# A change to a kernel

A Trainium2 kernel in Tile. Each change is traced through the code before it is run; then its result is given, and at the end why.

## The inputs

From the reference program:

~~~python
D_MODEL = 2048
BATCH = 1
SEQ = 256
DEPTH = 2
CHUNK = 64
EPS = 1e-6
D_POOL = D_MODEL // 2
POOL_WINDOWS = (2, 4, 8, 16)
N_POOL_GROUPS = len(POOL_WINDOWS)
POOL_GROUP = D_POOL // N_POOL_GROUPS
D_CONV = D_MODEL // 2
CONV_K = 31
D_AB_IN = D_POOL + 2 * D_CONV
D_SHORT = D_MODEL
SHORT_K = 3
D_FF = 4 * D_MODEL
N_EVEN = (DEPTH + 1) // 2
N_ODD = DEPTH // 2
DEPTH_2 = 1
N_ATT_HEADS = 8
HEAD_DIM = 128
ATT_WIDTH = N_ATT_HEADS * HEAD_DIM
MOBA_BLOCK = 256
MOBA_TOPK = 3
Q_CHUNK = 128
N_SGU_GROUPS = 8
SGU_GROUP_DIM = 128
SGU_WIDTH = N_SGU_GROUPS * SGU_GROUP_DIM
SGU_CHUNK = 128
IN_SPLITS = (ATT_WIDTH, ATT_WIDTH, ATT_WIDTH, ATT_WIDTH,
             SGU_WIDTH, SGU_WIDTH, SGU_WIDTH,
             D_MODEL, D_MODEL)
IN_WIDTH = 4 * ATT_WIDTH + 3 * SGU_WIDTH + 2 * D_MODEL
NEG_INF = -1e30
_drawn_inputs = setup_inputs
def setup_inputs(seed=0):
    out = dict(first_inputs(seed))
    for name, value in second_inputs(seed + 1).items():
        if name != "x":
            out[name + "_2"] = value
    return out
def setup_inputs(seed=0):
    import zlib
    import numpy as np
    out = dict(_drawn_inputs(seed))
    spreads = {}
    factors = {'ffn_pre_g': 2.84,
     'ffn_post_g': 3.299,
     'conv_ln_g': 4.443,
     'conv_ln_b': 5.141,
     'norm_g_2': 8.0,
     'q_norm_g_2': 30.011,
     'k_norm_g_2': 30.722,
     'sgu_norm_g_2': 27.69,
     'b_spatial_2': 5.959}
    for name, (base, spread) in spreads.items():
        noise = np.random.default_rng([zlib.crc32(name.encode()), seed]).standard_normal(out[name].shape)
        drawn = base * np.exp(spread * noise) if base else spread * noise
        out[name] = __import__('jax').numpy.asarray(drawn.astype(out[name].dtype))
    for name, factor in factors.items():
        out[name] = (out[name] * factor).astype(out[name].dtype)
    return out
~~~

## The kernel

This version passes the check below. Parts that the changes do not touch are left out, as marked.

~~~python
from collections import deque
import numpy as np
import concourse.bacc as bacc
import concourse.bass as bass
import concourse.tile as tile
from concourse import mybir
from concourse.bass_utils import run_bass_kernel_spmd
F32 = mybir.dt.float32
F32R = mybir.dt.float32r
AF = mybir.ActivationFunctionType
ALU = mybir.AluOpType
AX = mybir.AxisListType
P = 128
S = 256
D = 2048
KT = D // P
HALF = 1024
EPS = 1e-6
TAPS = 31
NB = 6
NRAW = 4
VG_FIRST = 12
VG_RAW = 3
NTMP = 10
WINDOWS = (2, 4, 8, 16)
NEG = -1e30
def stream():
    out = []
    def fm(arr, units, grouped=False):
        if grouped:
            out.extend(("g4", arr, tuple(units[:4]), i) for i in range(8))
            units = units[4:]
        for u in units:
            out.extend(("fm", arr, u, h) for h in range(2))
    def ffn(l):
        def f1(c):
            fm(f"w1_{l}", [c * 8 + i for i in range(8)], grouped=(c == 0))
        def f2(c):
            out.extend(("w2", f"w2_{l}", c, d) for d in range(16))
        f1(0)
        for c in range(1, 8):
            f1(c)
            f2(c - 1)
        f2(7)
    vg = [8 + b * 8 + j for j in range(8) for b in range(2)]
    fm("ab_in", vg[:VG_FIRST], grouped=True)
    out.extend(("raw", "ab_u", blk, i) for blk in range(2) for i in range(8))
    fm("ab_in", vg[VG_FIRST:16 - VG_RAW])
    out.extend(("raw", "ab_in", u, h) for u in vg[16 - VG_RAW:] for h in range(2))
    out.extend(("pool", "pool", 0, h) for h in range(2))
    for h in range(2):
        out.extend(("fm", "ab_out", d, h) for d in range(16))
    ffn(0)
    fm("sc_in", [b * 16 + j for j in range(16) for b in (1, 2, 0)], grouped=True)
    fm("sc_out", list(range(16)), grouped=True)
    ffn(1)
    for blk in (0, 2, 1, 3, 4, 5, 10, 11):
        out.extend(("as", "in2", blk, i) for i in range(8))
    fm("in2", [32 + j for j in range(8)])
    fm("in2", [24 + j for j in range(8)])
    fm("in2", [48 + j for j in range(8)])
    for d in range(16):
        fm("in2", [56 + d, 72 + d])
        out.extend([("fm1", "pa", d, 0), ("fm1", "pb", d, 0)])
    fm("out2", list(range(16)), grouped=True)
    return out
VEC = {}
def _vec(name, n):
    VEC[name] = (sum(v[1] for v in VEC.values()), n)
# ... lines 70 to 73 left out
NV = sum(v[1] for v in VEC.values())
class Body:
    def __init__(self, tc, aps):
        self.tc, self.nc, self.a = tc, tc.nc, aps
        self.seq = stream()
        self.n = len(self.seq)
        self.cur = self.prepped = self.loaded = 0
        self.raws, self.halves = {}, {}
        self.pending, self.late, self.waiting = [], [], []
        self.hooks, self.bg = deque(), deque()
        self.hold = False
        self.rate = 1
    def dma(self, upto):
        live = [j for j in self.halves if j >= self.cur and self.seq[j][0] == "raw"]
        while self.loaded < min(upto, self.n, min(live + [self.n]) + NRAW):
            t = self.rawp.tile([P, HALF], F32, name="raw", tag="raw")
            for o in range(0, HALF, HALF if self.loaded else HALF // 2):
                sl = slice(o, o + (HALF if self.loaded else HALF // 2))
                self.nc.sync.dma_start(t[:, sl], self.a["w"][self.loaded][:, sl])
            self.raws[self.loaded] = t
            self.loaded += 1
    def prep(self, upto):
        while self.prepped < min(upto, self.n):
            j = self.prepped
            self.dma(j + 1)
            if j not in self.raws:
                break
            raw = self.raws.pop(j)
            self.prepped += 1
            if self.seq[j][0] == "raw":
# ... lines 104 to 106 left out
            h = self.hp.tile([P, HALF], F32R, name="wh", tag="wh")
            l = self.hp.tile([P, HALF], F32R, name="wl", tag="wl")
# ... lines 109 to 113 left out
            if self.cur:
                self.dma(self.prepped + NRAW)
    def flush(self):
        todo, self.pending = self.pending, []
        for f in todo:
            rest = f()
            if callable(rest):
                self.waiting.append(rest)
        if not self.hold:
            todo, self.waiting = self.waiting, []
            for f in todo:
                f()
    def run_late(self):
        todo, self.late = self.late, []
        for f in todo:
            f()
    def take(self, key, n=1):
        for i in range(n):
            assert self.seq[self.cur + i][0] == key[0] and self.seq[self.cur + i][1] == key[1], (
                key, self.seq[self.cur + i])
        if self.hooks:
            self.hooks.popleft()()
        self.flush()
        self.prep(self.cur + NB)
        self.run_late()
        budget = n * self.rate
        while self.bg and budget > 0:
            budget -= self.bg.popleft()() or 0
        got = [self.halves.pop(self.cur + i) for i in range(n)]
        self.cur += n
        return got
    def mm(self, ps, wt, i, xs, k, first, last, wide=True):
        h, l = wt[0][:, i * P:(i + 1) * P], wt[1][:, i * P:(i + 1) * P]
        te = self.nc.tensor
        if wide:
            te.matmul(ps[:, 0:512], h, xs[:, k, 0:512], start=first, stop=False)
            te.matmul(ps[:, 256:512], l, xs[:, k, 0:256], start=False, stop=last)
        else:
            te.matmul(ps[:, 0:256], h, xs[:, k, 0:256], start=first, stop=False)
            te.matmul(ps[:, 0:256], h, xs[:, k, 256:512], start=False, stop=False)
            te.matmul(ps[:, 0:256], l, xs[:, k, 0:256], start=False, stop=last)
    def bank(self, name="ps"):
        return self.psp.tile([P, 512], F32, name=name, tag="ps")
    def unit(self, key, xs, evac, wide=True, nh=2, k0=0):
        got = self.take(key, nh)
        ps = self.bank()
        n = nh * 8
        for k in range(n):
            if key[0] == "raw":
                self.nc.tensor.matmul(ps[:, 0:256], got[k // 8][:, k % 8 * P:(k % 8 + 1) * P], xs[:, k0 + k],
                                      start=k == 0, stop=k == n - 1)
            else:
                self.mm(ps, got[k // 8], k % 8, xs, k0 + k, k == 0, k == n - 1, wide)
        self.pending.append(lambda: evac(ps))
    def group(self, key, fill, evacs, wide=True, first=None):
        xs = self.xs
        if first:
            for k in range(0, KT, 2):
                self.nc.sync.dma_start(self.x[:, k:k + 2], self.a["x"][:, k:k + 2])
                fill(k)
                fill(k + 1)
                if k < 2 * NB:
                    self.prep(k // 2 + 1)
                if k == 6:
                    self.load_consts()
                for e in range(2 if k else 0):
                    first(k - 2 + e)
        ps = [self.bank() for _ in range(4)]
        for i in range(8):
            h, l = self.take(("g4", key[1]))[0]
            for e in range(2):
                k = 2 * i + e
                if not first:
                    fill(k)
                for u in range(4):
                    o = (e * 4 + u) * P
                    self.mm(ps[u], (h[:, o:o + P], l[:, o:o + P]), 0, xs, k, k == 0, k == KT - 1, wide)
            if first and i == 5:
                first(KT)
        for u in range(4):
            self.pending.append(lambda u=u: evacs[u](ps[u]))
    def as_group(self, key, evac, fill=None):
        xs = self.xs
        ps = [self.bank() for _ in range(2)]
        te = self.nc.tensor
        for i in range(8):
            h, l = self.take(key)[0]
            for e in range(2):
                k = 2 * i + e
                if fill:
                    fill(k)
                wh, wl = h[:, e * 512:(e + 1) * 512], l[:, e * 512:(e + 1) * 512]
                for b in range(2):
                    xh = xs[:, k, b * P:(b + 1) * P]
                    xl = xs[:, k, 256 + b * P:256 + (b + 1) * P]
                    te.matmul(ps[b], xh, wh, start=k == 0, stop=False)
                    te.matmul(ps[b], xh, wl, start=False, stop=False)
                    te.matmul(ps[b], xl, wh, start=False, stop=k == KT - 1)
        self.pending.append(lambda: evac(ps))
    def raw_group(self, key, xf, evac):
        ps = [self.bank() for _ in range(2)]
        for i in range(8):
            w = self.take(key)[0]
            for e in range(2):
                k = 2 * i + e
                for b in range(2):
                    self.nc.tensor.matmul(ps[b], xf[:, k, b * P:(b + 1) * P], w[:, e * 512:(e + 1) * 512],
                                          start=k == 0, stop=k == KT - 1)
        self.pending.append(lambda: evac(ps))
    def tmp(self, name="tmp", w=S):
        return self.tp.tile([P, w], F32, name=name, tag="tmp")
    def small(self, n, name="sm"):
        return self.sp.tile([P, n], F32, name=name, tag=f"sm{n}", bufs={1: 2, 2: 14, 8: 16, 16: 6}[n])
    def v(self, name, i, n=1):
        o = VEC[name][0]
        return self.vec[:, o + i:o + i + n]
    def add_halves(self, out, ps):
        t = self.tmp("half")
        self.nc.scalar.activation(t, ps[:, 0:256], AF.Copy)
        self.nc.vector.tensor_tensor(out, ps[:, 256:512], t, ALU.add)
    def split(self, hi, lo, src):
        self.nc.scalar.activation(hi, src, AF.Copy)
        self.late.append(lambda: self.nc.vector.tensor_tensor(lo, src, hi.bitcast(F32), ALU.subtract))
    def stat(self, acc, src, k):
        if k == 0:
            self.nc.scalar.activation(acc, src, AF.Square)
        else:
            q = self.tmp("sq")
            self.nc.scalar.activation(q, src, AF.Square)
            self.nc.vector.tensor_tensor(acc, acc, q, ALU.add)
    def token_sums(self, tiles):
        ps = self.bank("ssq")
        n = len(tiles)
        for i, t in enumerate(tiles):
            for b in range(2):
                self.nc.tensor.matmul(ps[:, b:b + 1], t[:, b * P:(b + 1) * P], self.cst["ones"][:, 0:1],
                                      start=i == 0 and b == 0, stop=i == n - 1 and b == 1)
        return ps[:, 0:2]
    def rsqrt0(self, ssq, n, w):
        ve = self.nc.vector
        a, t, y = self.small(w), self.small(w), self.small(w)
        ve.tensor_scalar(a, ssq, 1.0 / n, EPS, ALU.mult, ALU.add)
        self.nc.scalar.activation(t, a, AF.Sqrt)
        ve.tensor_scalar(a, a, -0.5, None, ALU.mult)
        ve.reciprocal(y, t)
        return y, a
    def newton(self, y, a, out, w):
        ve = self.nc.vector
        u = self.small(w)
        if w == 2:
            for b in range(2):
                ve.tensor_scalar(u[:, b:b + 1], a[:, b:b + 1], y[:, b:b + 1], y[:, b:b + 1], ALU.mult, ALU.mult)
        else:
            ve.tensor_tensor(u, y, y, ALU.mult)
            ve.tensor_tensor(u, u, a, ALU.mult)
        ve.scalar_tensor_tensor(out, u, 1.5, y, ALU.add, ALU.mult)
        return out
    def rsqrt(self, ssq, n, w, out=None):
        y, a = self.rsqrt0(ssq, n, w)
        return self.newton(y, a, self.small(w) if out is None else out, w)
    def rsqrt_bcast(self, ssq, n, fold=None):
        nc, ve = self.nc, self.nc.vector
        if fold is not None:
            f2, s2 = self.small(2), self.small(2)
            ve.tensor_tensor(f2, fold, fold, ALU.mult)
            ve.tensor_tensor(s2, ssq, f2, ALU.mult)
            ssq = s2
        y, a = self.rsqrt0(ssq, n, 2)
        y0 = y
        if fold is not None:
            y0 = self.small(2)
            ve.tensor_tensor(y0, y, fold, ALU.mult)
        dg = self.dgp.tile([P, 512], F32R, name="dg", tag="dg")
        ps = self.bank("bc")
        for b in range(2):
            nc.scalar.activation(dg[:, b * P:(b + 1) * P], self.cst["ident"], AF.Copy, scale=y0[:, b:b + 1])
        nc.tensor.matmul(ps[:, 0:256], self.ones_r, dg[:, 0:256], start=True, stop=False)
        out = self.newton(y, a, self.small(2), 2)
        if fold is not None:
            y1 = self.small(2)
            ve.tensor_tensor(y1, out, fold, ALU.mult)
            out = y1
        for b in range(2):
            ve.scalar_tensor_tensor(dg[:, 256 + b * P:384 + b * P], self.cst["ident"], out[:, b:b + 1],
                                    dg[:, b * P:(b + 1) * P].bitcast(F32), ALU.mult, ALU.subtract)
        nc.tensor.matmul(ps[:, 0:256], self.ones_r, dg[:, 256:512], start=False, stop=True)
        return ps[:, 0:256]
    def bcast(self, col):
        dg = self.tmp("diag")
        for b in range(2):
            self.nc.vector.tensor_scalar(dg[:, b * P:(b + 1) * P], self.cst["ident"], col[:, b:b + 1], None, ALU.mult)
        ps = self.bank("bc")
        self.nc.tensor.matmul(ps[:, 0:256], self.cst["ones"], dg, start=True, stop=True)
        return ps[:, 0:256]
    def warm(self, func):
        d = self.small(1, "warm")
        self.nc.scalar.activation(d, self.one, func)
    def fill_plain(self, g):
        def fill(k):
            hi, lo = self.xs[:, k, 0:256], self.xs[:, k, 256:512]
            self.nc.scalar.activation(hi, self.x[:, k], AF.Copy, scale=g[:, k:k + 1])
            self.nc.vector.scalar_tensor_tensor(lo, self.x[:, k], g[:, k:k + 1], hi.bitcast(F32),
                                                ALU.mult, ALU.subtract)
        return fill
    def fill_post(self, rps, g):
        m, plain = self.m, self.fill_plain(g)
        def fill(k):
            t = self.tmp("upd")
            self.nc.vector.tensor_tensor(t, m[:, k], rps, ALU.mult)
            self.nc.vector.tensor_tensor(self.x[:, k], self.x[:, k], t, ALU.add)
            plain(k)
        return fill
    def prenorm_hooks(self, gap=1):
        acc = self.accp.tile([P, S], F32, name="acc", tag="acc")
        self.hold = True
        def h0():
            for k in range(KT):
                self.stat(acc, self.x[:, k], k)
        def h1():
            ssq = self.token_sums([acc])
            self.rsqrt(ssq, D, 2, out=self.rcol)
        def h2():
            ps = self.bcast(self.rcol)
            self.nc.scalar.activation(self.rbc, ps, AF.Copy)
            self.hold = False
        nop = [lambda: None] * gap
        self.hooks.extend([h0] + nop + [h1] + nop + [h2])
    def m_stat(self, d, g):
        m, gain = self.m, lambda: self.nc.scalar.activation(m[:, d], m[:, d], AF.Copy, scale=g[:, d:d + 1])
        if d == 0:
            self.acc = self.accp.tile([P, S], F32, name="acc", tag="acc")
            self.nc.scalar.activation(self.acc, m[:, d], AF.Square)
            gain()
            return
        q = self.tmp("sq")
        self.nc.scalar.activation(q, m[:, d], AF.Square)
        gain()
        if d == KT - 1:
            self.sq_last = q
            return
        self.late.append(lambda: self.nc.vector.tensor_tensor(self.acc, self.acc, q, ALU.add))
        if d == KT - 3:
            self.warm(AF.Sqrt)
    def end_phase(self, fold=None):
        self.flush()
        self.run_late()
        return self.rsqrt_bcast(self.token_sums([self.acc, self.sq_last]), D, fold)
    def mixer0(self):
        nc, tc, xs, m = self.nc, self.tc, self.xs, self.m
        ve, sc, te = nc.vector, nc.scalar, nc.tensor
        with tc.tile_pool(name="l0", bufs=1) as p, tc.tile_pool(name="l0r", bufs=3) as pr:
            ut = p.tile([P, 2, 1024], F32, name="ut")
            win = p.tile([P, 4, 384], F32, name="win")
            cv = p.tile([P, 8, S], F32, name="cv")
            xp = p.tile([P, 8, 512], F32R, name="xp")
            st = {}
            def ev_u(c):
                def f(ps):
                    for b in range(2):
                        sc.activation(ut[:, b, c * 512:(c + 1) * 512], ps[b], AF.Copy, scale=self.rcol[:, b:b + 1])
                return f
            def pool(j):
                ps = self.bank("pool")
                g = j // 2
                te.matmul(ps[:, 0:256], ut[:, 0, j * P:(j + 1) * P], win[:, g, 0:256], start=True, stop=False)
                te.matmul(ps[:, 128:256], ut[:, 1, j * P:(j + 1) * P], win[:, g, 256:384], start=False, stop=True)
                sc.activation(xp[:, j, 0:256], ps[:, 0:256], AF.Copy)
                ve.tensor_tensor(xp[:, j, 256:512], ps[:, 0:256], xp[:, j, 0:256].bitcast(F32), ALU.subtract)
            def ev_v(j):
                def f(ps):
                    t = pr.tile([P, TAPS - 1 + S], F32, name="vt", tag="vt", bufs=8)
                    st["v", j] = t
                    ve.memset(t[:, 0:TAPS - 1], 0.0)
                    ve.tensor_tensor(t[:, TAPS - 1:], ps[:, 0:256], self.rbc, ALU.mult)
                return f
            def ev_g(j):
                def f(ps):
                    t = st["v", j]
                    s, sg = self.tmp("gs"), self.tmp("sig")
                    ve.tensor_tensor(s, ps[:, 0:256], self.rbc, ALU.mult)
                    sc.activation(sg, s, AF.Sigmoid)
                    self.late.append(lambda: ve.tensor_tensor(t[:, TAPS - 1:], t[:, TAPS - 1:], sg, ALU.mult))
                    if j % 2 == 0:
                        return
                    pair = ((j - 1, st["v", j - 1]), (j, t))
                    self.bg.extend([lambda a=a: tap0(*a) for a in pair])
                    self.bg.extend([lambda k=k, a=a: tap(*a, k) for k in range(1, TAPS) for a in pair])
                    self.bg.extend([lambda a=a: total(a[0]) for a in pair])
                    if j == 7:
                        self.bg.extend(norm)
                return f
            def tap0(j, t):
                ve.tensor_scalar(cv[:, j], t[:, 0:S], self.v("conv_w", j * TAPS), self.v("conv_b", j),
                                 ALU.mult, ALU.add)
                return 1
            def tap(j, t, k):
                ve.scalar_tensor_tensor(cv[:, j], t[:, k:k + S], self.v("conv_w", j * TAPS + k), cv[:, j],
                                        ALU.mult, ALU.add)
                return 1
            def total(j):
                if j == 0:
                    st["ln"] = self.lnp.tile([P, 512], F32, name="ln")
                te.matmul(st["ln"][:, 0:256], self.cst["ones"], cv[:, j], start=j == 0, stop=j == 7)
            def mean():
                st["mean"] = self.accp.tile([P, S], F32, name="mean", tag="lnr")
                sc.activation(st["mean"], st["ln"][:, 0:256], AF.Copy, scale=1.0 / 1024)
                self.warm(AF.Sqrt)
                return 1
            def center(j):
                ve.tensor_tensor(cv[:, j], cv[:, j], st["mean"], ALU.subtract)
                q = st["q", j] = self.tmp("sq")
                sc.activation(q, cv[:, j], AF.Square)
                return 1
            def var(j):
                te.matmul(st["ln"][:, 256:512], self.cst["ones"], st["q", j], start=j == 0, stop=j == 7)
            def ln_rs():
                row = self.sp.tile([1, S], F32, name="row", tag="row", bufs=1)
                sc.activation(row, st["ln"][0:1, 256:512], AF.Copy)
                ps = self.bank("lnv")
                for b in range(2):
                    te.matmul(ps[:, b:b + 1], row[:, b * P:(b + 1) * P], self.cst["ones"][0:1, 0:1],
                              start=b == 0, stop=b == 1)
                st["rb"] = self.accp.tile([P, S], F32, name="lnr", tag="lnr")
                sc.activation(st["rb"], self.rsqrt_bcast(ps[:, 0:2], 1024), AF.Copy)
                self.warm(AF.Silu)
                return 6
            def act(j):
                t, y = self.tmp("ln"), self.tmp("ys")
                ve.tensor_tensor(t, cv[:, j], st["rb"], ALU.mult)
                sc.activation(y, t, AF.Silu, bias=self.v("ln_b", j), scale=self.v("ln_g", j))
                self.split(xs[:, 8 + j, 0:256], xs[:, 8 + j, 256:512], y)
                return 2
            norm = [mean, lambda: center(0)]
            for i in range(1, 8):
                norm += [lambda i=i: center(i), lambda i=i: var(i - 1)]
            norm += [lambda: var(7), ln_rs] + [lambda j=j: act(j) for j in range(8)]
            g = self.v("mix_pre", 0, 16)
            acc = self.accp.tile([P, S], F32, name="acc", tag="acc")
            plain = self.fill_plain(g)
            def stats(k):
                if k == 0:
                    self.warm(AF.Sqrt)
                if k < KT:
                    self.stat(acc, self.x[:, k], k)
                    return
                for k in (KT - 2, KT - 1):
                    self.stat(acc, self.x[:, k], k)
                sc.activation(self.ones_r, self.cst["ones"], AF.Copy)
                self.rsqrt(self.token_sums([acc]), D, 2, out=self.rcol)
                sc.activation(self.rbc, self.bcast(self.rcol), AF.Copy)
                self.warm(AF.Sigmoid)
            key = ("fm", "ab_in")
            raw = ("raw", "ab_in")
            evs = [e(j) for j in range(8) for e in (ev_v, ev_g)]
            self.group(key, plain, evs[:4], wide=False, first=stats)
            self.rate = 3
            for e in evs[4:VG_FIRST]:
                self.unit(key, xs, e, wide=False)
            for k in range(KT):
                sc.activation(m[:, k], self.x[:, k], AF.Copy, scale=g[:, k:k + 1])
            nc.sync.dma_start(win, self.a["win"])
            self.rate = 10
            for c in range(2):
                self.raw_group(("raw", "ab_u"), m, ev_u(c))
            for i, e in enumerate(evs[VG_FIRST:]):
                is_raw = VG_FIRST + i >= 16 - VG_RAW
                self.rate = 8 if is_raw else 3
                self.unit(raw if is_raw else key, m if is_raw else xs, e, wide=False)
            for j in range(8):
                pool(j)
            got = self.take(("pool", "pool"), 2)
            def ev_pool(i, ps):
                t = self.tmp("mix")
                ve.tensor_scalar(t, ps[:, 0:256], self.v("pool_scale", i), None, ALU.mult)
                self.split(xs[:, i, 0:256], xs[:, i, 256:512], t)
            for g in range(4):
                for e in range(2):
                    ps = self.bank()
                    for k in range(2):
                        i = g * 4 + e * 2 + k
                        self.mm(ps, got[i // 8], i % 8, xp, 2 * g + k, k == 0, k == 1, wide=False)
                    self.pending.append(lambda i=2 * g + e, ps=ps: ev_pool(i, ps))
                self.flush()
            self.run_late()
            def ev_a(d):
                return lambda ps: sc.activation(m[:, d], ps[:, 0:256], AF.Copy)
            def ev_b(d):
                def f(ps):
                    ve.tensor_tensor(m[:, d], m[:, d], ps[:, 0:256], ALU.add)
                    self.m_stat(d, self.v("mix_post", 0, 16))
                return f
            self.rate = 4
            for d in range(16):
                self.unit(("fm", "ab_out"), xs, ev_a(d), wide=False, nh=1)
            while self.bg:
                self.bg.popleft()()
                if len(self.late) > 1:
                    self.run_late()
            self.run_late()
            self.rate = 1
            for d in range(16):
                self.unit(("fm", "ab_out"), xs, ev_b(d), wide=False, nh=1, k0=8)
            return self.end_phase()
    def ffn(self, l, rps):
        nc, m = self.nc, self.m
        ve, sc = nc.vector, nc.scalar
        with self.tc.tile_pool(name=f"ffn{l}", bufs=2) as p:
            hid = {}
            def ev1(c, i):
                def f(ps):
                    if i == 0:
                        hid[c] = p.tile([P, 8, 512], F32R, name="hid", tag="hid")
                    s = p.tile([P, S], F32, name="s", tag="s", bufs=10)
                    self.add_halves(s, ps)
                    def rest():
                        a, q = self.tmp("relu"), self.tmp("a2")
                        ve.scalar_tensor_tensor(a, s, 0.0, self.rbc, ALU.max, ALU.mult)
                        sc.activation(q, a, AF.Square)
                        self.split(hid[c][:, i, 0:256], hid[c][:, i, 256:512], q)
                    return rest
                return f
            def f1(c, first=0):
                for i in range(first, 8):
                    self.unit(("fm", f"w1_{l}"), self.xs, ev1(c, i))
            def ev2(c, d):
                def f(ps):
                    if c == 7 and d == 15:
                        ve.tensor_tensor(m[:, d], m[:, d], ps[:, 0:256], ALU.add)
                        return self.m_stat(d, self.v("ffn_post", 16 * l, 16))
                    if c == 0:
                        sc.activation(m[:, d], ps[:, 0:256], AF.Copy)
                    else:
                        ve.tensor_tensor(m[:, d], m[:, d], ps[:, 0:256], ALU.add)
                    ve.tensor_tensor(m[:, d], m[:, d], ps[:, 256:512], ALU.add)
                    if c == 7:
                        self.m_stat(d, self.v("ffn_post", 16 * l, 16))
                return f
            def f2(c):
                for d in range(16):
                    self.unit(("w2", f"w2_{l}"), hid[c], ev2(c, d), nh=1, wide=(c, d) != (7, 15))
            fill = self.fill_post(rps, self.v("ffn_pre", 16 * l, 16))
            self.group(("fm", f"w1_{l}"), fill, [ev1(0, i) for i in range(4)])
            self.prenorm_hooks()
            f1(0, 4)
            for c in range(1, 8):
                f1(c)
                f2(c - 1)
            f2(7)
            return self.end_phase()
    def mixer1(self, rps):
        nc, m, xs = self.nc, self.m, self.xs
        ve, sc = nc.vector, nc.scalar
        with self.tc.tile_pool(name="sc", bufs=4) as p:
            st = {}
            r2 = p.tile([P, S], F32, name="r2", bufs=1)
            def ev_c(j):
                def f(ps):
                    st["c", j] = p.tile([P, S], F32, name="c", tag="c")
                    self.add_halves(st["c", j], ps)
                return f
            def ev_u(j):
                def f(ps):
                    s = p.tile([P, S], F32, name="u", tag="u")
                    self.add_halves(s, ps)
                    ve.tensor_tensor(s, s, st["c", j], ALU.mult)
                    def rest():
                        if j == 0:
                            ve.tensor_tensor(r2, self.rbc, self.rbc, ALU.mult)
                        t = p.tile([P, 2 + S], F32, name="cu", tag="cu")
                        ve.memset(t[:, 0:2], 0.0)
                        ve.tensor_tensor(t[:, 2:], s, r2, ALU.mult)
                        o = st["o", j] = p.tile([P, S], F32, name="co", tag="co")
                        ve.tensor_scalar(o, t[:, 0:S], self.v("sc_w", 3 * j), None, ALU.mult)
                        for k in (1, 2):
                            ve.scalar_tensor_tensor(o, t[:, k:k + S], self.v("sc_w", 3 * j + k), o,
                                                    ALU.mult, ALU.add)
                    return rest
                return f
            def ev_b(j):
                def f(ps):
                    s = p.tile([P, S], F32, name="b", tag="b")
                    self.add_halves(s, ps)
                    return lambda: ve.tensor_tensor(m[:, j], s, st["o", j], ALU.mult)
                return f
# ... lines 598 to 604 left out
            def ev_o(d):
                def f(ps):
                    if d == 15:
                        sc.activation(m[:, d], ps[:, 0:256], AF.Copy)
                    else:
                        self.add_halves(m[:, d], ps)
                    self.m_stat(d, self.v("mix_post", 16, 16))
                return f
# ... lines 613 to 619 left out
    def hybrid(self, rps):
        nc, tc, m, xs, cst = self.nc, self.tc, self.m, self.xs, self.cst
        ve, sc, te = nc.vector, nc.scalar, nc.tensor
        att, su = m[:, 0:8], m[:, 8:16]
        ss8 = lambda: self.small(8)
        scale = 128.0 ** -0.5
        st = {}
        pb = tc.tile_pool(name="b2", bufs=1)
        p0 = pb.__enter__()
        vb = p0.tile([P, 2, 1024], F32, name="vb")
        for i, w in enumerate("qks"):
            nc.sync.dma_start(cst["g" + w], self.a["rows"][i].partition_broadcast(P))
        with tc.tile_pool(name="att", bufs=2) as p:
            qk = {w: p.tile([P, 8, S], F32, name=w, bufs=1) for w in "qk"}
            v = p.tile([P, 2, 1024], F32, name="v", bufs=1)
            def ev_qk(w, c):
                def f(ps):
                    t = [p.tile([P, 512], F32, name="tok", tag="tok", bufs=4) for _ in range(2)]
# ... lines 638 to 640 left out
                    for b in range(2):
                        q = p.tile([P, 512], F32, name="tsq", tag="tsq", bufs=1)
                        sc.activation(q, t[b], AF.Square)
                        ve.tensor_reduce(ss[:, 4 * b:4 * b + 4], q.rearrange("p (h d) -> p h d", h=4),
                                         AX.X, ALU.add)
                    def norm():
                        r8 = self.rcol[:, :, None].to_broadcast([P, 2, 4])
                        halves = lambda a: a.rearrange("p (b h) -> p b h", b=2)
# ... lines 649 to 658 left out
                    def turn(b):
                        pt = self.bank("tr")
                        for h in range(4):
                            te.transpose(pt[:, h * P:(h + 1) * P], t[b][:, h * P:(h + 1) * P], cst["ident"])
                        sc.activation(qk[w][:, 4 * c:4 * c + 4, b * P:(b + 1) * P],
                                      pt.rearrange("p (h t) -> p h t", h=4), AF.Copy)
                        return 1
                    return lambda: self.bg.extend([norm, lambda: 1, lambda: 1, lambda: turn(0), lambda: turn(1)])
                return f
            def ev_tok(dst, c):
                def f(ps):
                    for b in range(2):
                        sc.activation(dst[:, b, c * 512:(c + 1) * 512], ps[b], AF.Copy,
                                      scale=self.rcol[:, b:b + 1])
                return f
            def scores(h):
# ... lines 675 to 677 left out
                t = p.tile([P, 384], F32, name="lg", tag="lg")
# ... lines 679 to 692 left out
            def turn_p(h):
                ps = self.bank("pt")
                for i in range(3):
                    te.transpose(ps[:, i * P:(i + 1) * P], st["p", h][:, i * P:(i + 1) * P], cst["ident"])
                t = st["pt", h] = p.tile([P, 384], F32, name="pt", tag="pt")
                sc.activation(t, ps[:, 0:384], AF.Copy)
                return 1
            def heads_out(h):
                ps = self.bank("o")
                t = st["pt", h]
                te.matmul(ps[:, 0:256], v[:, 0, h * P:(h + 1) * P], t[:, 0:256], start=True, stop=False)
                te.matmul(ps[:, 128:256], v[:, 1, h * P:(h + 1) * P], t[:, 256:384], start=False, stop=True)
                sc.activation(att[:, h], ps[:, 0:256], AF.Copy)
                return 1
# ... lines 707 to 727 left out
        pxa = tc.tile_pool(name="xab", bufs=1)
        px = pxa.__enter__()
        xa = px.tile([P, 8, 512], F32R, name="xa")
        xb = px.tile([P, 8, 512], F32R, name="xb")
        with tc.tile_pool(name="sgu", bufs=1) as p:
            wt = p.tile([P, 8, P], F32, name="wt")
            bs = p.tile([P, 8, P], F32, name="bs")
# ... lines 735 to 738 left out
            ss = p.tile([P, 16], F32, name="ss")
            def gelu_v(b):
                sc.activation(vb[:, b], vb[:, b], AF.Gelu_apprx_tanh)
                return 1
            def ssq_v(b, c):
                q = p.tile([P, 512], F32, name="q", tag="q")
                sc.activation(q, vb[:, b, c * 512:(c + 1) * 512], AF.Square)
                o = 8 * b + 4 * c
                ve.tensor_reduce(ss[:, o:o + 4], q.rearrange("p (h d) -> p h d", h=4), AX.X, ALU.add)
                return 2
            def rs_v():
                st["rs"] = self.rsqrt(ss, 128, 16)
                return 4
            def norm_v(b, g):
                sl = vb[:, b, g * P:(g + 1) * P]
                ve.scalar_tensor_tensor(sl, sl, st["rs"][:, 8 * b + g:8 * b + g + 1], cst["gs"], ALU.mult, ALU.mult)
                return 1
            def spatial(g):
                ps = self.bank("sp")
                for n in range(2):
                    te.matmul(ps[:, n * P:(n + 1) * P], vb[:, n, g * P:(g + 1) * P], wt[:, g],
                              start=n == 0, stop=n == 1)
                t = self.tmp("sp")
                ve.tensor_tensor(t.rearrange("p (n t) -> p n t", n=2),
                                 ps[:, 0:256].rearrange("p (n t) -> p n t", n=2),
                                 bs[:, g, None, :].to_broadcast([P, 2, P]), ALU.add)
                ve.tensor_tensor(su[:, g], su[:, g], t, ALU.mult)
                return 2
# ... lines 767 to 770 left out
            def ev_ub(j):
                def f(ps):
                    s = self.tmp("ub")
                    self.add_halves(s, ps)
                    ve.tensor_tensor(s, s, self.rbc, ALU.mult)
                    sc.activation(su[:, j], s, AF.Gelu_apprx_tanh)
                return f
            def ev_z(src, dst, j):
                def f(ps):
                    s, z = self.tmp("z"), self.tmp("sz")
                    self.add_halves(s, ps)
                    ve.tensor_tensor(s, s, self.rbc, ALU.mult)
                    sc.activation(z, s, AF.Silu)
                    def g():
                        ve.tensor_tensor(z, z, src[:, j], ALU.mult)
                        sc.activation(dst[:, j, 0:256], z, AF.Copy)
                        ve.tensor_tensor(dst[:, j, 256:512], z, dst[:, j, 0:256].bitcast(F32), ALU.subtract)
                    self.late.append(g)
                return f
# ... lines 790 to 802 left out
        with tc.tile_pool(name="gate", bufs=2) as p:
            def ev_gate(w):
                def f(ps):
                    s = self.tmp("g")
                    self.add_halves(s, ps)
                    ve.tensor_tensor(s, s, self.rbc, ALU.mult)
                    z = st["gate", w] = p.tile([P, S], F32, name="gate" + w, tag="gate" + w)
                    sc.activation(z, s, AF.Sigmoid)
                return f
            def ev_proj(w, d):
                def f(ps):
                    s = self.tmp("y")
                    self.add_halves(s, ps)
                    if w == "a":
                        ve.tensor_tensor(m[:, d], s, st["gate", w], ALU.mult)
                    else:
                        ve.tensor_tensor(s, s, st["gate", w], ALU.mult)
                        ve.tensor_tensor(m[:, d], m[:, d], s, ALU.add)
                return f
            for d in range(16):
                self.unit(key, xs, ev_gate("a"))
                self.unit(key, xs, ev_gate("b"))
                self.unit(("fm1", "pa"), xa, ev_proj("a", d), nh=1)
                self.unit(("fm1", "pb"), xb, ev_proj("b", d), nh=1)
            def ev_out(d):
                def f(ps):
                    t = p.tile([P, S], F32, name="res", tag="res", bufs=4)
                    ve.tensor_tensor(t, self.x[:, d], ps[:, 0:256], ALU.add)
                    ve.tensor_tensor(t, t, ps[:, 256:512], ALU.add)
                    nc.sync.dma_start(self.a["out"][:, d], t)
                return f
            self.flush()
            self.run_late()
            key = ("fm", "out2")
            self.group(key, self.fill_split(m), [ev_out(d) for d in range(4)])
            for d in range(4, 16):
                self.unit(key, xs, ev_out(d))
            self.flush()
        pxa.__exit__(None, None, None)
        pb.__exit__(None, None, None)
    def drain(self):
        while self.bg:
            self.bg.popleft()()
        self.run_late()
    def fill_split(self, src):
        def fill(k):
            hi, lo = self.xs[:, k, 0:256], self.xs[:, k, 256:512]
            self.nc.scalar.activation(hi, src[:, k], AF.Copy)
            self.nc.vector.tensor_tensor(lo, src[:, k], hi.bitcast(F32), ALU.subtract)
        return fill
    def load_consts(self):
        nc, a = self.nc, self.a
        nc.sync.dma_start(self.cst_all[:, 0:NSHAPE], a["cst"])
        nc.sync.dma_start(self.vec[:, 32:], a["vec"][:, 32:])
    def build(self):
        nc, tc, a = self.nc, self.tc, self.a
        with tc.tile_pool(name="base", bufs=1) as base, \
                tc.tile_pool(name="raw", bufs=NRAW) as self.rawp, \
                tc.tile_pool(name="wts", bufs=NB) as self.hp, \
                tc.tile_pool(name="tmp", bufs=NTMP) as self.tp, \
                tc.tile_pool(name="small", bufs=4) as self.sp, \
                tc.tile_pool(name="acc", bufs=2) as self.accp, \
                tc.tile_pool(name="dg", bufs=1) as self.dgp, \
                tc.tile_pool(name="ps", bufs=7, space=bass.MemoryType.PSUM) as self.psp, \
                tc.tile_pool(name="ln", bufs=1, space=bass.MemoryType.PSUM) as self.lnp:
            self.x = base.tile([P, KT, S], F32, name="x")
            self.m = base.tile([P, KT, S], F32, name="m")
            self.xs = base.tile([P, KT, 512], F32R, name="xs")
            self.vec = base.tile([P, NV], F32, name="vec")
            self.rbc = base.tile([P, S], F32, name="rbc")
            self.rcol = base.tile([P, 2], F32, name="rcol")
            self.cst_all = cst = base.tile([P, NC], F32, name="cst")
            self.cst = {}
            self.one = base.tile([P, 1], F32, name="one")
            nc.vector.memset(self.one, 1.0)
            self.ones_r = base.tile([P, P], F32R, name="ones_r")
            o = 0
            for name, w in CST:
                self.cst[name] = cst[:, o:o + w]
                o += w
            nc.scalar.dma_start(self.vec[:, 0:32], a["vec"][:, 0:32])
            rps = self.mixer0()
            rps = self.ffn(0, rps)
            rps = self.mixer1(rps)
            rps = self.ffn(1, rps)
            self.hybrid(rps)
CST = (("ident", P), ("ones", P), ("mask", 2 * P), ("gq", P), ("gk", P), ("gs", P))
NC = sum(w for _, w in CST)
NSHAPE = NC - 3 * P
def shape_constants():
    t = np.arange(P)
    mask = np.zeros((P, 2 * P), np.float32)
    mask[:, P:] = np.where(t[None, :] <= t[:, None], 0.0, NEG)
    return np.concatenate([np.eye(P, dtype=np.float32), np.ones((P, P), np.float32), mask], axis=1)
def window_means():
    s, t = np.arange(S)[:, None], np.arange(S)[None, :]
    out = np.empty((P, len(WINDOWS), 384), np.float32)
    for g, w in enumerate(WINDOWS):
        a = np.where((s <= t) & (t - s < w), 1.0 / np.minimum(t + 1, w), 0.0) - (s == t)
        out[:, g, 0:256] = a[0:P]
        out[:, g, 256:384] = a[P:, P:]
    return out
def columns(a):
    return np.asarray(a).reshape(-1, P).T
def weight_stream(i):
    def fm(w):
        kt, n = w.shape[0] // P, w.shape[1] // P
        return w.reshape(kt // 8, 8, P, n, P).transpose(3, 0, 2, 1, 4)
    in2 = i["w_in_2"][0]
    pw = i["pool_w"][0].reshape(2, 2, 2, P, 2, P)
    src = {"ab_in": fm(i["ab_w_in"][0]), "ab_out": fm(i["ab_w_out"][0]),
           "pool": pw.transpose(0, 3, 1, 4, 2, 5)[None],
           "sc_in": fm(i["sc_w_in"][0]), "sc_out": fm(i["sc_w_out"][0]),
           "in2": fm(in2), "pa": fm(i["w_proj_a_2"][0]), "pb": fm(i["w_proj_b_2"][0]),
           "out2": fm(i["w_out_2"][0])}
    by_row = {n: w.reshape(8, 2, P, -1, 512).transpose(3, 0, 2, 1, 4)
              for n, w in (("in2", in2), ("ab_u", i["ab_w_in"][0]))}
    for l in range(2):
        src[f"w1_{l}"] = fm(i["ffn_w1"][l])
        src[f"w2_{l}"] = i["ffn_w2"][l].reshape(8, 8, P, 16, P).transpose(0, 3, 2, 1, 4)
    seq = stream()
    out = np.empty((len(seq), P, HALF), np.float32)
    for j, (kind, name, a, b) in enumerate(seq):
        if kind == "g4":
            for q, u in enumerate(a):
                out[j].reshape(P, 2, 4, P)[:, :, q] = src[name][u, b // 4, :, 2 * (b % 4):2 * (b % 4) + 2]
            continue
# ... lines 930 to 934 left out
    cols = {"mix_pre": columns(i["mix_pre_g"]), "mix_post": columns(i["mix_post_g"]),
            "ffn_pre": columns(i["ffn_pre_g"]), "ffn_post": columns(i["ffn_post_g"]),
            "pool_scale": columns(i["pool_scale"]),
            "conv_w": i["conv_w"][0].reshape(TAPS, 8, P).transpose(2, 1, 0).reshape(P, -1),
            "conv_b": columns(i["conv_b"]), "ln_g": columns(i["conv_ln_g"]), "ln_b": columns(i["conv_ln_b"]),
            "sc_w": i["sc_conv_w"][0].reshape(3, KT, P).transpose(2, 1, 0).reshape(P, -1),
# ... lines 941 to 946 left out
def kernel(**inputs):
    ins = arrays({n: np.asarray(v) for n, v in inputs.items()})
    nc = bacc.Bacc("TRN2", target_bir_lowering=False, num_devices=1)
    aps = {n: nc.dram_tensor(f"{n}_dram", list(v.shape), mybir.dt.from_np(v.dtype), kind="ExternalInput").ap()
           for n, v in ins.items()}
    aps["out"] = nc.dram_tensor("out_dram", [P, KT, S], F32, kind="ExternalOutput").ap()
    with tile.TileContext(nc) as tc:
        Body(tc, aps).build()
    r = run_bass_kernel_spmd(nc, [{f"{n}_dram": v for n, v in ins.items()}], core_ids=[0])
    got = r.results[0]["out_dram"]
    return np.ascontiguousarray(got.transpose(2, 1, 0)).reshape(1, S, D)
~~~

## The check

Each version is built for the chip and then run in the instruction-level simulator with its race detector on. The run must end, and the outputs must be finite and agree with the reference within bounds. A version can fail by a data race, a semaphore race, a deadlock, NaN or inf, wrong values, a read of memory that it has not written, or a refusal by the build. The simulator fills memory that was never written with NaN and refuses most reads of bytes that still belong to an earlier tile. Tile gives a tile its slot at its first write; tiles of one tag take their slots in the order in which the code first writes them, while other ready work may be reordered; a deadlock over slots is found when the kernel is built. The race detector takes semaphore waits and drains, with what follows from them, as order. Queue order serves between TensorE's matmuls and transposes, except in the row-tile case below; on another engine it does not order a compute instruction's write after an earlier compute instruction's read, whatever the distance. It also counts as data races, when nothing orders them, two engines on one PSUM bank and 32-partition quadrant, reads included; two matmuls from different row tiles of one tiling mode into one bank and quadrant; and two Pool instructions in which different Q7 cores both read or both write the same 16 partitions, the cores being counted from each operand's start partition. A wait on an engine's compute instruction covers its earlier compute instructions. Most reads of SBUF or PSUM bytes last written under another tensor's name are refused, padding included.

## Change 1, to the kernel above

~~~diff
--- before.py
+++ after.py
@@ -19,8 +19,9 @@
 TAPS = 31
 NB = 6
 NRAW = 4
-VG_FIRST = 12
-VG_RAW = 3
+VG_FIRST = 16
+VG_RAW = 0
+U_RAW = 1
 NTMP = 10
 WINDOWS = (2, 4, 8, 16)
 NEG = -1e30
@@ -44,7 +45,7 @@
         f2(7)
     vg = [8 + b * 8 + j for j in range(8) for b in range(2)]
     fm("ab_in", vg[:VG_FIRST], grouped=True)
-    out.extend(("raw", "ab_u", blk, i) for blk in range(2) for i in range(8))
+    out.extend(("raw" if blk < U_RAW else "as", "ab_u", blk, i) for blk in range(2) for i in range(8))
     fm("ab_in", vg[VG_FIRST:16 - VG_RAW])
     out.extend(("raw", "ab_in", u, h) for u in vg[16 - VG_RAW:] for h in range(2))
     out.extend(("pool", "pool", 0, h) for h in range(2))
@@ -474,7 +475,10 @@
             nc.sync.dma_start(win, self.a["win"])
             self.rate = 10
             for c in range(2):
-                self.raw_group(("raw", "ab_u"), m, ev_u(c))
+                if c < U_RAW:
+                    self.raw_group(("raw", "ab_u"), m, ev_u(c))
+                else:
+                    self.as_group(("as", "ab_u"), ev_u(c))
             for i, e in enumerate(evs[VG_FIRST:]):
                 is_raw = VG_FIRST + i >= 16 - VG_RAW
                 self.rate = 8 if is_raw else 3
~~~

### Trace

1. The hunks, in order.
   - Constants: VG_FIRST 12→16, VG_RAW 3→0, new U_RAW = 1.
   - `stream()`: the eight "ab_u" entries of blk 1 change kind from "raw" to "as".
   - `mixer0`: for c = 1 the call becomes `as_group(("as", "ab_u"), ev_u(1))`, which touches two "ps" banks, `xs`, and the "wh"/"wl" tags.

2. Stream counts. `vg` has 16 units. `fm("ab_in", vg[:16], grouped=True)` gives 8 g4 entries for four units, then 12 units × 2 = 24 fm entries. Then come 8 raw and 8 as entries. `vg[16:16]` is empty, and `vg[16 - 0:]` = `vg[16:]` is empty too, so no "raw ab_in" entries remain. Pool entries follow.

3. Consumer counts. `self.group` takes 8 g4 entries. `for e in evs[4:VG_FIRST]` runs 12 units with nh = 2, so 24 entries. `raw_group` takes 8 with kind "raw", and `as_group` takes 8 with `self.take(key)`, key ("as", "ab_u"). `evs[16:]` is empty, so the last loop does nothing. The `take` of ("pool", "pool") then meets pool entries. The assert in `take` holds throughout.

4. Does the host pack "as ab_u" in the layout `as_group` reads? `by_row` includes "ab_u", with shape (blk, 8, P, 2, 512). The branch by kind is in the left-out lines 930 to 934. The reads are identical in both groups: `w[:, e * 512:(e + 1) * 512]` in raw and `h[:, e * 512:(e + 1) * 512]` in as. Whether the hidden branch selects by name or kind is not visible; "as" on "in2" uses the same `by_row` dictionary, so a by_row lookup for either kind is consistent with it.

5. Does `prep` treat "as" as a split kind? Its visible test is `if self.seq[j][0] == "raw"`; everything else reaches `h` and `l` tiles. The in2 "as" entries use that path. The middle of `prep` is left out.

6. Operand meaning: does `xs` hold the same as `m`? `m[:, k]` is x·g from `sc.activation(m[:, k], self.x[:, k], AF.Copy, scale=g[:, k:k + 1])`. `fill_plain(g)` writes hi = x·g rounded to F32R and lo = x·g − hi. `as_group` adds xh·wh + xh·wl + xl·wh, leaving out only the lo·lo term. `ev_u` scales by `rcol` per token either way, so the values agree closely.

7. Is `xs` still intact at c = 1? Later writers are `act(j)` to `xs[:, 8 + j, ...]`, run from `bg`, and `ev_pool` to `xs[:, 0..7]`. Formerly all gate and value units that read `xs` preceded `norm`, except that the last three were raw and read `m`. That makes this the place to examine: `norm` is appended when `ev_g(7)` runs, with `evs[15]` now finished before the u groups.

8. Running `bg`. Each pair adds 2 + 60 + 2 = 64 items, of which 62 cost 1 and the totals cost 0. `ev_g(1)` is in the first group, flushed at the first unit's take; `ev_g(3)`, `ev_g(5)`, `ev_g(7)` follow evs 7, 11, 15. The rate is 3 with n = 2, so budget 6 per take. `flush` precedes the `bg` loop. The 12 unit takes spend 72. Cost queued altogether is 4 × 62 = 248 before `norm`.

9. The u groups have n = 1, rate 10, so 10 per take. The 16 takes spend 160. Sum 72 + 160 = 232, under 248 taps. So `norm` has not begun by the last `as_group` take; budget overshoot cannot occur with cost-1 items. `act` therefore has not been traced, and `xs[:, 8:16]` is unchanged through all eight `as_group` steps. The first take of the raw group flushes `ev_g(7)`, so its items are queued in order.

10. Next takes: pool take n = 2, rate now stays 10 rather than 8 or 3, giving 20: total 252. That finishes 248 taps and then `mean` (1), `center(0)` (1), `center(1)` (1), with `var(0)` returning None, `center(2)` (1). `act` is still far off. Then pool uses `xs[:, 0:8]` in `ev_pool` after the last read.

11. But is `ev_u(1)` flushed before `pool(j)` reads `ut`? `as_group` appends its `evac` to `pending`. `for j in range(8): pool(j)` comes directly after the now empty unit loop, and the pool `take` that would flush comes after it. Formerly, the units with raw keys did a `take` and so a `flush` between them. Now nothing flushes: `raw_group` c = 0's evac is flushed by the first take of `as_group`, but c = 1's stays pending.

12. Effect. `pool(4)` to `pool(7)` read `ut[:, 0, j * P:(j + 1) * P]`, columns 512 to 1023, which only `ev_u(1)` writes. Those bytes are unwritten in program order. `ut` has been first written by `ev_u(0)`, so it has a slot and the upper columns hold NaN fill, or an earlier tile's bytes. Tile derives its dependencies from traced order, so no wait makes the matmul follow the later write.

13. Does `hold` or `late` matter? `self.hold` is False here, and `late` does not carry `ev_u`. `win` is loaded by a DMA before. Nothing closes step 11.

14. Forecast: the first fault is certain on every schedule: the `pool(4)` matmul reads half of `ut` before anything writes it. It should surface as a read of unwritten memory ahead of any NaN in an output.

Verdict before the run: it reads memory that it has not written, or goes out of bounds (chance of passing: 4 in 100).

### Result

The version read memory that it had not written, or went out of bounds.

~~~text
RuntimeError: Attempt to read data for sbuf tensor ut_99 (id: 15) accessed memory that's uninitialized
~~~

## Trying a fix

Steps 11 and 12 found this fault. `ut_99` is the `ut` tile: with `evs[16:]` empty, no `take` flushes the evacuation `ev_u(1)` before `pool(4)` to `pool(7)` read columns 512 to 1023. A repair can supply that flush after the u groups and before the first `pool(j)`.

~~~diff
--- before.py
+++ after.py
@@ -484,4 +484,5 @@
                 self.rate = 8 if is_raw else 3
                 self.unit(raw if is_raw else key, m if is_raw else xs, e, wide=False)
+            self.flush()
             for j in range(8):
                 pool(j)
~~~

`pending` then holds only `ev_u(1)`, so `ut` is complete before `pool(0)`, and `bg` counts do not move. The pool take still ends after `center(2)`, leaving the squares of `center(1)` and `center(2)` unread. With the eight `mix` tiles held by `late` they fill exactly the ten `tmp` slots, so no deadlock is expected. The main remaining risk is the left-out host packing of the "as" entries of "ab_u", likely chosen by the name in `by_row`. Chance of passing: 88 in 100.

The patched version passed the check.

The pass confirms that the added `self.flush()` cures the fault and that no slot deadlock follows; it was not run on a chip. The change stays whole. What goes is the deferral of `ev_u(1)`, now traced before `pool(0)` to `pool(3)`, which do not need it; a flush just before `pool(4)` would also serve. The forecast's doubt on the host packing rested on left-out lines, and the pass answers it.

## Why change 1 failed

The rule comes from the code: an evacuation traced after its reader gives the reader nothing to wait for, so each deferred one needs a flush before its first reader. Before the change `evs[12]` gave that protection: the `take` of its `unit` came after both u groups and ran `ev_u(1)`. A chip would be harmed: the code makes half of `xp` from whatever those bytes held (not run).

The trace in hindsight. The forecast was right. Step 11 decided it, with step 12 giving the columns.

Step 7: "with evs[15] now finished before the u groups" is false; its matmuls are issued there, but `ev_g(7)` runs at the first `raw_group` take, as step 9 says.

Step 11: "the units with raw keys did a `take`" is true, but it does not name the unit that ran `ev_u(1)`. With 12 and 3, `evs[12]` is an "fm" unit (12 >= 13 is false), and its take came first.

Step 14: "the `pool(4)` matmul reads half of `ut`" is false; its two matmuls read columns 512 to 639 of each block, an eighth of `ut` together. The half belongs to `pool(4)` to `pool(7)` together.

The counts 72, 160, 232, 248 and 252 hold. Steps 4 and 5 rested on left-out lines; the failing run did not settle the "as" packing, and the pass of the patched version bears it out.

To carry over. When a constant makes a loop empty in a kernel with deferred evacuations, find which `take` in that loop flushed the pending writes, and check that another flush comes before their first reader.
